# A change to a kernel

A Trainium2 kernel in raw Bass for eight cores. Each change is traced through the code before it is run; then its result is given, and at the end why.

## The inputs

From the reference program:

~~~python
D_MODEL = 1024
BATCH = 1
SEQ = 1024
DEPTH = 1
CHUNK = 64
Q_BLOCK = 128
EPS = 1e-6
A_HEADS = 8
A_HEAD_DIM = 64
A_Q_LORA = 256
A_KV_LORA = 256
IDX_HEADS = 8
IDX_DIM = 64
IDX_TOPK_MAX = 256
ATTN_SCALE = A_HEAD_DIM ** -0.5
IDX_SCALE = (IDX_HEADS * IDX_DIM) ** -0.5
B_HEADS = 4
B_HEAD_DIM = 128
B_QK = B_HEADS * B_HEAD_DIM
CONV_WIDTH = 4
REL_BUCKETS = 32
REL_MAX_DIST = 128
MEM_LEN = 256
X_HEADS = 4
X_HEAD_DIM = 128
P_HEADS = 8
N_KEYS = 128
N_EXPERTS = N_KEYS * N_KEYS
P_TOPK = 16
P_QDIM = 256
P_TOKEN_BLOCK = 128
COL_WIDTHS = (A_Q_LORA, A_KV_LORA, IDX_DIM, IDX_HEADS, B_QK, B_QK, B_QK, B_QK, B_HEADS, B_HEADS)
IN_COLS = sum(COL_WIDTHS)
MIX_WIDTH = A_HEADS * A_HEAD_DIM + B_HEADS * B_HEAD_DIM
kernel_name = 'hybrid_dsa_gdn_peer_block'
~~~

The reference program's inputs, by name, type and shape, before any split over the cores:

~~~text
x: float32 [1, 1024, 1024]
mem: float32 [1, 256, 1024]
g_mix: float32 [1, 1024]
w_in: float32 [1, 1024, 2640]
g_cq: float32 [1, 256]
g_ckv: float32 [1, 256]
g_kidx: float32 [1, 64]
w_uq: float32 [1, 256, 8, 64]
w_iq: float32 [1, 256, 8, 64]
w_uk: float32 [1, 256, 8, 64]
w_uv: float32 [1, 256, 8, 64]
rel_bias: float32 [32, 8]
conv_w: float32 [1, 4, 1536]
A_log: float32 [1, 4]
dt_bias: float32 [1, 4]
g_onorm: float32 [1, 128]
w_out: float32 [1, 1024, 1024]
g_cross: float32 [1, 1024]
g_mem: float32 [1, 1024]
wq_x: float32 [1, 1024, 4, 128]
wk_x: float32 [1, 1024, 4, 128]
wv_x: float32 [1, 1024, 4, 128]
wo_x: float32 [1, 4, 128, 1024]
g_ffn: float32 [1, 1024]
w_pq: float32 [1, 1024, 8, 256]
sub_keys: float32 [1, 8, 2, 128, 128]
u_emb: float32 [1, 16384, 1024]
v_emb: float32 [1, 16384, 1024]
g_final: float32 [1024]
~~~

## The kernel

This version passes the check below. Parts that the changes do not touch are left out, as marked.

~~~python
from contextlib import ExitStack, contextmanager
import math
import numpy as np
import concourse.bass as bass
from concourse import mybir
P = 128
CORES = 8
D_MODEL, SEQ = 1024, 1024
NT = SEQ // P
OWN = NT - 1
DK = D_MODEL // P
CHUNK = 64
EPS = 1e-6
A_HEADS, A_DIM, A_LORA = 8, 64, 256
IDX_HEADS, IDX_DIM, TOPK = 8, 64, 256
B_HEADS, B_DIM = 4, 128
B_QK = B_HEADS * B_DIM
CONV = 4
MEM, X_HEADS, X_DIM = 256, 4, 128
P_HEADS, N_KEYS, P_TOPK = 8, 128, 16
N_EXPERTS = N_KEYS * N_KEYS
REL_BUCKETS, REL_MAX_DIST = 32, 128
NEAR = 2 * P
NREL = 3 * P
COL_IDX = 2 * A_LORA
COL_QKV = COL_IDX + IDX_DIM + IDX_HEADS
COL_Z = COL_QKV + 3 * B_QK
COL_AB = COL_Z + B_QK
IN_COLS = COL_AB + 2 * B_HEADS
L_IDX = A_LORA
L_W = L_IDX + IDX_DIM
# ... lines 32 to 42 stand in the diff
INADMISSIBLE = -2e30
F32 = mybir.dt.float32
U32 = mybir.dt.uint32
F32R = mybir.dt.float32r
ALU = mybir.AluOpType
ACT = mybir.ActivationFunctionType
AX = mybir.AxisListType
# ... lines 50 to 55 left out
class Order:
    def __init__(self, eng, sem, base=0):
        self.eng, self.sem, self.base, self.n = eng, sem, base, 0
    def then(self, ins):
        self.n += 1
        ins.then_inc(self.sem, 1)
        self.eng.wait_ge(self.sem, self.base + self.n)
def bcast(ap, axis, n):
    shape = list(ap.shape)
    shape.insert(axis, n)
    return ap.unsqueeze(axis).to_broadcast(shape)
def wait(eng, sem, value):
    if not isinstance(value, int) or value > 0:
        eng.wait_ge(sem, value)
# ... lines 70 to 74 left out
        last = pe.matmul(out, lhsT=ll, rhs=rh, start=False, stop=(k == chunks - 1))
    return last
def inputs(nc, a, hT, hL, lat, cq, ssq, zs, xkT, xv, ident, loads):
# ... lines 78 to 84 left out
    with ExitStack() as ctx:
        sb = lambda n, sh, dt=F32: ctx.enter_context(nc.sbuf_tensor(n, sh, dt))
# ... lines 87 to 116 left out
        def memory_load(eng, j):
            if j >= 2:
                eng.wait_ge(s["kv_mm"], j - 1)
# ... lines 120 to 153 left out
        def _(pe):
            def turn(n):
                pe.wait_ge(s["scaled"], n + 1)
                if n >= 2:
                    if n - 2 < MT:
                        pe.wait_ge(s["turned"], n - 1)
                    else:
                        pe.wait_ge(s["lowed"], n - 1 - MT)
                for k in range(DK):
                    last = pe.transpose(pst[:, n % 2, k * P:(k + 1) * P], rows[:, n % NB, k * P:(k + 1) * P], ident)
                last.then_inc(s["transposed"], 1)
# ... lines 165 to 185 left out
        def _(act):
# ... lines 187 to 199 left out
            def turn(n):
                if n + 1 < N and n != MT - 1:
                    roots(n + 1)
                if n == MT + 1:
                    high(0)
                if n == N - 3:
                    high(1)
                act.wait_ge(s["transposed"], n + 1)
                out = memT[:, :, toks(n)] if n < MT else hT[:, :, toks(tiles[n - MT])]
                act.activation(out, pst[:, n % 2, :].rearrange("p (k n) -> p k n", k=DK), ACT.Copy).then_inc(s["turned"], 1)
                if n == MT - 1:
                    roots(n + 1)
# ... lines 212 to 292 left out
def project_delta(nc, a, hT, hL, wc, nat, qn, ident, score, top8, adm):
# ... lines 294 to 305 left out
    with ExitStack() as ctx:
        sb = lambda n, sh, dt=F32: ctx.enter_context(nc.sbuf_tensor(n, sh, dt))
        wch, wcl = sb("pj_wch", [P, 2, DK, P], F32R), sb("pj_wcl", [P, 2, DK, P], F32R)
        conv = sb("pj_conv", [P, 2, SEQ])
        square = sb("pj_square", [P, NT, P])
# ... lines 311 to 318 left out
        before = lambda c: sum(len(parts_of(i)) for i in range(c))
# ... lines 320 to 365 left out
        def _(act):
            def chunk_high(c):
                if c >= 2:
                    act.wait_ge(s[f"wc_loaded{c % 2}"], 16 * (c // 2))
                    act.wait_ge(s["chunk_done"], before(c - 1))
                act.activation(wch[:, c % 2], wc[:, c % 2], ACT.Copy).then_inc(s["wc_high"], 1)
            def token_major_out(c):
                src = pst[:, c % 2, :].rearrange("p (t n) -> p t n", t=NT)
                if normed[c]:
                    wait(act, s["squared"], normed_to(c) - 1)
                for i, part in enumerate(parts_of(c)):
                    act.wait_ge(s["nat_done"], before(c) + i + 1)
                    tiles = slice(part.start // P, part.stop // P)
                    if not normed[c]:
                        act.activation(nat[:, tiles, B_HEADS + chunks[c][1], :], src[:, tiles], ACT.Copy).then_inc(s["value_staged"], 1)
# ... lines 381 to 385 left out
            def last_tap(c, i):
                act.wait_ge(s["chunk_done"], before(c) + i + 1)
                if c >= 2:
                    act.wait_ge(s["nat_done"], before(c - 1))
                part = parts_of(c)[i]
                src = slice(QT - P, QT) if is_q[c] else part
                act.activation(conv[:, c % 2, part], psn[:, c % 2, src], ACT.Copy, scale=cw[:, place[c], CONV - 1:CONV]).then_inc(s["tap_done"], 1)
            def silu(c, i):
                act.wait_ge(s["conv_done"], before(c) + i + 1)
# ... lines 395 to 431 left out
        def _(dve):
            order = Order(dve, s["conv_step"])
            rounds = top_rounds(dve, order, score, top8, adm, range(ROUNDS_FIRST, ROUNDS_LAST))
            def fill(n):
                for _ in range(n):
                    next(rounds, None)
            def stage_out(c):
# ... lines 439 to 445 left out
                else:
                    dve.tensor_tensor(nat[:, :, chunks[c][1], :], src, bcast(rinv[:, r, :], 2, P), ALU.mult).then_inc(s["key_staged"], 1)
# ... lines 448 to 450 left out
            for c in range(CH):
                for i, part in enumerate(parts_of(c)):
                    fill(FILLS[c][i])
                    dve.wait_ge(s["tap_done"], before(c) + i + 1)
                    for tap in reversed(range(CONV - 1)):
# ... lines 456 to 458 left out
                        else:
                            first = max(part.start, back)
                            out, src = conv[:, c % 2, first:part.stop], psn[:, c % 2, first - back:part.stop - back]
                        ins = dve.scalar_tensor_tensor(out, src, cw[:, place[c], tap:tap + 1], out, ALU.mult, ALU.add)
                        if tap:
                            order.then(ins)
# ... lines 465 to 470 left out
            for turned in range(last_long(CH), CH):
                stage_out(turned)
            fill(TOPK)
def shape_constants():
    i = np.arange(P)
    same = (i[:, None] // CHUNK) == (i[None, :] // CHUNK)
    j_le_i = i[:, None] <= i[None, :]
# ... lines 478 to 484 stand in the diff
    large = exact + (np.log(np.maximum(n, exact).astype(np.float32) / np.float32(exact)) / np.float32(math.log(REL_MAX_DIST / exact)) * np.float32(half - exact)).astype(np.int32)
    bucket = np.where(rel > 0, half, 0) + np.where(n < exact, n, np.minimum(large, half - 1))
    b = np.arange(REL_BUCKETS)[:, None]
    relhot = (b == bucket[None, :]).astype(np.float32) - (b == half - 1).astype(np.float32)
    f = lambda z: np.ascontiguousarray(z).astype(np.float32)
# ... lines 490 to 499 stand in the diff
    m = np.zeros((P, SEQ), np.float32)
    m[:, :(CORES - 1 - core) * P] = INADMISSIBLE
    m[:CHUNK, SEQ - CHUNK:] = INADMISSIBLE
    return m
def prepare(nc, a, lat, cq, ssq, relb, gains, consts, tri, adm, keysT, qT, latT, score, top8, gatings, early):
    beta, g, eg, etail, dch, beg = gatings
    H, B = IDX_HEADS, B_HEADS
    with ExitStack() as ctx:
        sb = lambda n, sh, dt=F32: ctx.enter_context(nc.sbuf_tensor(n, sh, dt))
# ... lines 509 to 514 left out
        widx = sb("sp_widx", [P, H])
        dtb, alog = sb("sp_dtb", [P, B]), sb("sp_alog", [P, B])
        size, soft, gate, sums = sb("sp_size", [P, NT, B]), sb("sp_soft", [P, NT, B]), sb("sp_gate", [P, NT, B]), sb("sp_sums", [P, 4, NT, B])
# ... lines 518 to 548 left out
        def _(act):
            act.wait_ge(s["eps_ready"], 1)
            act.activation(root[:, 0:NT + 1], ssq[:, 0:NT + 1], ACT.Sqrt, bias=epst[:, 0:1], scale=1.0 / A_LORA)
            act.activation(root[:, NT + 1:], ssq[:, NT + 1:], ACT.Sqrt, bias=epst[:, 0:1], scale=1.0 / IDX_DIM).then_inc(s["rooted"], 1)
            for i, (src, tiles, gain, out) in enumerate(banks):
                act.wait_ge(s["transposed"], i + 1)
                act.activation(out, ps[:, i % USED, 0:len(tiles) * P], ACT.Copy, scale=gains[:, gain:gain + 1]).then_inc(s["lat_ready"], 1)
            def gates():
                act.activation(beta[:, :, :], lat[:, :, L_B:L_B + B], ACT.Sigmoid).then_inc(s["beta_ready"], 1)
                act.wait_ge(s["rows_loaded"], 32)
                act.activation(alog[:, :], alog[:, :], ACT.Exp).then_inc(s["alog_done"], 1)
# ... lines 560 to 562 left out
                act.activation(soft[:, :, :], size[:, :, :], ACT.Exp, scale=-1.0).then_inc(s["negexp_done"], 1)
# ... lines 564 to 571 left out
                act.activation(dch[:, :, :, :], sums[:, 2:4], ACT.Exp).then_inc(s["exps_done"], 1)
# ... lines 573 to 581 left out
            for i in range(index_from, nj):
                name, lhsT, rhs, width, out, scale, needs = jobs[i]
                act.wait_ge(s["proj_mm"], i + 1)
                act.activation(out, ps[:, 4 + (i - index_from) % 3, 0:width], ACT.Copy, scale=scale).then_inc(s["evac"], 1)
        @block.tensor
        def _(pe):
            pe.matmul(ps[0:A_HEADS, USED, 0:NREL], lhsT=relb[:, :], rhs=consts["relhot"], start=True, stop=True).then_inc(s["bias_mm"], 1)
# ... lines 589 to 595 left out
            def job(i):
                name, lhsT, rhs, width, out, scale, needs = jobs[i]
                pe.wait_ge(s[name], 16)
                bank = early_bank(i) if i < index_from else 4 + (i - index_from) % 3
                pe.wait_ge(s["lat_ready"], max(needs, bank + 1))
# ... lines 601 to 629 left out
        def _(dve):
# ... lines 631 to 640 left out
            for half in range(2):
                ts = slice(half * 4, half * 4 + 4)
                dve.tensor_tensor(lat[:, ts, 0:A_LORA], lat[:, ts, 0:A_LORA], bcast(rinv[:, ts], 2, A_LORA), ALU.mult).then_inc(s["normed"], 1)
# ... lines 644 to 646 left out
            dve.tensor_tensor(gate[:, :, :], lat[:, :, L_A:L_A + B], row(dtb), ALU.add).then_inc(s["dt_added"], 1)
# ... lines 648 to 651 left out
            def gates():
                dve.wait_ge(s["negexp_done"], 1)
                dve.tensor_scalar(soft[:, :, :], soft[:, :, :], 1.0, None, ALU.add).then_inc(s["plus_one_done"], 1)
# ... lines 655 to 657 left out
                dve.scalar_tensor_tensor(soft[:, :, :], gate[:, :, :], 0.0, soft[:, :, :], ALU.max, ALU.add).then_inc(s["soft_ready"], 1)
# ... lines 659 to 664 left out
                dve.tensor_copy(sums[:, :, :, :].rearrange("p a t h -> p (a t h)"), ps[:, USED, 0:4 * NT * B]).then_inc(s["sums_ready"], 1)
                dve.wait_ge(s["sums_ready"], 1)
                dve.tensor_copy(g[:, :, :], sums[:, 0])
                dve.tensor_tensor(etail[:, :, :], sums[:, 1], sums[:, 0], ALU.subtract).then_inc(s["tail_ready"], 1)
# ... lines 669 to 678 left out
            for h in range(H):
                dve.wait_ge(s["relu_done"], h + 1)
                dve.scalar_tensor_tensor(score, dots_[:, h % 3, :], widx[:, h:h + 1], score if h else adm, ALU.mult, ALU.add).then_inc(s["relu_used"], 1)
                dve.wait_ge(s["relu_used"], h + 1)
                next(steps, None)
            for _ in top_rounds(dve, order, score, top8, adm, range(ROUNDS_FIRST)):
                pass
def mixers(nc, a, heads, gatings, nat, qn, zs, score, top8, adm, mix, spare, consts, late):
# ... lines 687 to 712 stand in the diff
        psS = ps[:, 4:6, :].rearrange("p a n -> p (a n)")
        psO = ps[:, 7, :]
# ... lines 715 to 725 stand in the diff
            sp.dma_start(shifted.rearrange("p (h c) -> p h c", h=H), bass.AP(a["bias_rows"].tensor, 0, [[1, P], [NREL, H], [1, NEAR]])).then_inc(s["shifted_loaded"], 16)
            sp.dma_start(gon[:, :], a["g_onorm"].partition_broadcast(P)).then_inc(s["gon_loaded"], 16)
            keys_place, tile_places = late
            sp.wait_ge(s["k_mm"], NT)
            for t, (dst, src) in enumerate(tile_places):
                sp.wait_ge(s["side_ready"], t + 1)
                sp.dma_start(dst, src).then_inc(s["late"], 16)
            sp.wait_ge(s["dots_mm"], H)
# ... lines 734 to 736 left out
        def _(pe):
            def dots(h):
                if h >= 1:
                    pe.wait_ge(s["logit_done"], h)
                for c in range(0, SEQ, 512):
                    last = pe.matmul(psS[:, c:c + 512], lhsT=qT[rows_of(h), h // 2, :], rhs=keysT[rows_of(h), h // 2, c:c + 512], start=True, stop=True)
                last.then_inc(s["dots_mm"], 1)
            def each(out, lhsT, rhs):
                for h in range(B):
                    last = pe.matmul(out[:, h], lhsT=lhsT(h), rhs=rhs(h), start=True, stop=True)
                return last
            row_bank, kk_bank = (bank[5], bank[7]), (bank[6], bank[3])
            def k_transposed(t):
                for h in range(B):
                    last = pe.transpose(bank[4][:, h], nat[:, t, h, :], ident)
                last.then_inc(s["k_mm"], 1)
                wait(pe, s["dexp_ready"], t - 1)
                for h in range(B):
                    last = pe.matmul(row_bank[t % 2][:, h], lhsT=g[:, t, h:h + 1].to_broadcast([P, P]), rhs=ident, start=True, stop=True)
                last.then_inc(s["row_mm"], 1)
            k_transposed(0)
            for t in range(NT):
                pe.wait_ge(s["kT_ready"], t + 1)
                if t + 1 < NT:
                    k_transposed(t + 1)
                wait(pe, s["m_ready"], t - 1)
                each(kk_bank[t % 2], lambda h: kT_[:, t % 2, h, :], lambda h: kT_[:, t % 2, h, :]).then_inc(s["kk_mm"], 1)
# ... lines 764 to 766 left out
            pe.wait_ge(s["dexp_ready"], NT)
# ... lines 768 to 771 left out
            pe.wait_ge(s["m_ready"], NT)
            each(bank[6], lambda h: qT_[:, h, :], lambda h: kT_[:, OWN % 2, h, :]).then_inc(s["qk_mm"], 1)
            pe.wait_ge(s["shifted_loaded"], 16)
            for j in range(4):
                last = pe.matmul(ps[:, j, :], lhsT=consts["flip"], rhs=shifted[:, j * 512:(j + 1) * 512], start=True, stop=True)
            last.then_inc(s["bias_mm"], 1)
            pe.wait_ge(s["intra_ready"], 1)
            for h in range(B):
                last = pe.transpose(bank[4][:, h], intra[:, h, :], ident)
            last.then_inc(s["intraT_mm"], 1)
            def transpose_probs(n, half):
                pe.wait_ge(s["exp_done"], n + 1)
                wait(pe, s["prob_ready"], 2 * n + half)
                for j in range(HALF_T):
                    last = pe.transpose(bank[6][:, j], logit[n % 2][:, (half * HALF_T + j) * P:(half * HALF_T + j + 1) * P], ident)
                last.then_inc(s["prob_mm"], 1)
            def weigh_values(n):
                pe.wait_ge(s["prob_ready"], 2 * n + 2)
                if n == 0:
                    pe.wait_ge(s["v_ready"], NT)
# ... lines 792 to 818 stand in the diff
            def carry_v(t, c):
                r = slice(c * CHUNK, (c + 1) * CHUNK)
                pe.wait_ge(s["wT_ready"], t + 1)
                pe.wait_ge(s["state_ready"], 2 * t + c + 1)
                for h in range(B):
                    last = pe.matmul(bank[3][r, h], lhsT=wT[:, h, r], rhs=state[:, c, h, :], start=True, stop=True)
                last.then_inc(s["vp_mm"], 1)
            def carry_state(t, c):
                r = slice(c * CHUNK, (c + 1) * CHUNK)
                pe.wait_ge(s["vnew_ready"], 2 * t + c + 1)
                if t < OWN or c == 0:
                    for h in range(B):
                        last = pe.matmul(bank[3][:, h], lhsT=ktail[r, t % 2, h, :], rhs=vnew[r, h, :], start=True, stop=True)
                    last.then_inc(s["kv_mm"], 1)
# ... lines 833 to 885 stand in the diff
                act.wait_ge(s["k_mm"], t + 1)
                if t >= 2:
                    act.wait_ge(s["kk_mm"], t - 1)
                act.activation(kT_[:, t % 2], bank[4], ACT.Copy).then_inc(s["kT_ready"], 1)
                act.wait_ge(s["dexp_ready"], t + 1)
                act.activation(decay[:, t % 2], decay[:, t % 2], ACT.Exp).then_inc(s["decay_ready"], 1)
            act.wait_ge(s["q_mm"], 1)
            act.activation(qT_[:, :, :], bank[4], ACT.Copy)
            act.activation(qdT[:, :, :], bank[5], ACT.Copy).then_inc(s["qT_ready"], 1)
            act.wait_ge(s["bias_mm"], 1)
            act.activation(near[:, :, :].rearrange("p h c -> p (h c)"), ps[:, 0:4, :].rearrange("p a n -> p (a n)"), ACT.Copy).then_inc(s["near_ready"], 1)
            act.wait_ge(s["intraT_mm"], 1)
            act.activation(intraT[:, :, :], bank[4], ACT.Copy).then_inc(s["intraT_ready"], 1)
            for t in range(NT):
                act.wait_ge(s["v_mm"], t + 1)
                act.activation(v[:, t, :], ps[:, 6 + t % 2, :], ACT.Copy).then_inc(s["v_ready"], 1)
            def probs_out(n, half):
                act.wait_ge(s["prob_mm"], 2 * n + half + 1)
# ... lines 904 to 940 stand in the diff
                    pool.wait_ge(s["dexp_ready"], t - 1)
                pool.tensor_tensor(dmg[:, t % 2], bcast(dmask, 1, B), wide(g, t), ALU.add).then_inc(s["dmg_ready"], 1)
            def weighed(t):
                pool.wait_ge(s["decay_ready"], t + 1)
                if t >= 2:
                    pool.wait_ge(s["m_ready"], t - 1)
                pool.tensor_tensor(dstr[:, t % 2], decay[:, t % 2], wide(beta, t), ALU.mult).then_inc(s["dstr_ready"], 1)
# ... lines 948 to 953 left out
            def spread(t):
                e = t % 2
                if t >= 2:
                    pool.wait_ge(s["uw_mm"], t - 1)
                elif t == 0:
                    pool.wait_ge(s["bias_mm"], 1)
                mask = bcast(consts["submask"].rearrange("p (b j) -> p b j", b=NSUB), 1, B)
                for w in range(2):
                    own = subinv[:, w, :, t * B:(t + 1) * B].rearrange("p j h -> p h j")
                    last = pool.tensor_tensor(inv[:, e, w].rearrange("p h (b j) -> p h b j", b=NSUB), bcast(own, 2, NSUB), mask, ALU.mult)
                last.then_inc(s["inv_spread"], 1)
                pool.tensor_tensor(vb[:, e], nat[:, t, B:], wide(beta, t), ALU.mult)
                pool.tensor_tensor(kbg[:, e], nat[:, t, 0:B], wide(beg, t), ALU.mult)
# ... lines 967 to 978 stand in the diff
        @block.vector
        def _(dve):
            order = Order(dve, s["vorder"])
            def decay_logs(t):
                dve.wait_ge(s["dmg_ready"], t + 1)
                dve.wait_ge(s["row_mm"], t + 1)
                if t >= 2:
                    dve.wait_ge(s["dstr_ready"], t - 1)
                dve.tensor_tensor(decay[:, t % 2], dmg[:, t % 2], (bank[5], bank[7])[t % 2], ALU.subtract).then_inc(s["dexp_ready"], 1)
            rounds = top_rounds(dve, order, score, top8, adm, range(ROUNDS_LAST, TOPK // 8))
            def fill(n):
                for _ in range(n):
                    next(rounds, None)
            fill(3)
            decay_logs(0)
            for t in range(NT):
                if t + 1 < NT:
                    decay_logs(t + 1)
                fill(1 if t % HALF_T < HALF_T - 1 else 0)
# ... lines 998 to 1053 stand in the diff
                if h >= 2:
                    dve.wait_ge(s["prob_mm"], 2 * (h - 1))
                dve.tensor_tensor(logit[h % 2], psS, score, ALU.add).then_inc(s["logit_done"], 1)
            def largest(h):
                x = logit[h % 2]
# ... lines 1059 to 1089 stand in the diff
            dve.wait_ge(s["orinv_ready"], 1)
            dve.tensor_tensor(mix[:, W4:].rearrange("p (h n) -> p h n", n=P), o[:, :, :], bcast(orinv[:, :], 2, P), ALU.mult)
def inverse_root(pool, order, out, squares, power):
    order.then(pool.tensor_tensor(out, squares[:, 0:1], squares[:, 1:2], ALU.add))
    order.then(pool.tensor_scalar(out, out, 1.0 / D_MODEL, EPS, ALU.mult, ALU.add))
    order.then(pool.tensor_tensor(out, out, power, ALU.pow))
def cross_attention(nc, mix, x, w, ident, first, first_loaded, late, late_loaded, wq, wo, kT, v, gain_cross, gain_ffn, places, outT, squares_out):
    H, SCALE = X_HEADS, X_DIM ** -0.5
    HALF_K = DK // 2
    with ExitStack() as ctx:
        sb = lambda n, sh: ctx.enter_context(nc.sbuf_tensor(f"ca_{n}", sh, F32))
        xqT = sb("xqT", [P, H, P])
        oT = sb("oT", [P, H, P])
        mixT, xT = (places[0][:, i] for i in range(2))
        prob = places[1][:, 0, :].rearrange("p (h n) -> p h n", h=H)
        probT = places[1][:, 1, :].rearrange("p (h m n) -> p h m n", h=H, m=2)
        junk = places[2]
        largest, nmax, rsum, rinv = (sb(n, [P, H]) for n in ("largest", "nmax", "rsum", "rinv"))
# ... lines 1108 to 1116 left out
        def _(sp):
            sp.dma_start(*first).then_inc(first_loaded, 16)
# ... lines 1119 to 1121 left out
        def _(pe):
# ... lines 1123 to 1133 left out
            for half in range(2):
                for k in range(DK):
                    last = pe.matmul(ps[:, 2 + half, :], lhsT=mixT[:, k, :], rhs=half_of(w[:, k, :], half), start=(k == 0), stop=(k == DK - 1))
                last.then_inc(s["y_mm"], 1)
# ... lines 1138 to 1157 left out
            last.then_inc(s["o_mm"], 1)
            pe.wait_ge(s["oT_ready"], 1)
            pe.wait_ge(first_loaded, 16)
            for half in range(2):
                for h in range(H):
                    last = pe.matmul(ps[:, 2 + half, :], lhsT=oT[:, h, :], rhs=half_of(wo[:, h, :], half), start=(h == 0), stop=(h == H - 1))
                last.then_inc(s["y_mm"], 1)
            turn_x(1)
        @block.scalar
        def _(act):
            def squares(norm, sums):
                for half in range(2):
                    act.wait_ge(s["added"], 2 * norm + half + 1)
                    act.activation(junk[:, half, :], half_of(x, half), ACT.Square, accum_out=sums[:, half:half + 1]).then_inc(s["squared"], 1)
            act.wait_ge(s["mix_turned"], 1)
            act.activation(mixT[:, 0:HALF_K, :], by_k(ps[:, 0, :]), ACT.Copy).then_inc(s["mix_evac"], 1)
            squares(0, ssq)
            act.wait_ge(s["q_mm"], 1)
            act.activation(xqT[:, :, :], by_k(ps[:, 4, :]), ACT.Copy).then_inc(s["q_ready"], 1)
            act.wait_ge(s["max_ready"], 1)
            for h in range(H):
                act.activation(prob[:, h, :], psL[:, h, :], ACT.Exp, bias=nmax[:, h:h + 1], scale=scale[:, 0:1], accum_out=rsum[:, h:h + 1]).then_inc(s["exp_done"], 1)
            act.wait_ge(s["probT_mm"], 1)
            act.activation(probT[:, 0:2, :, :], psT[:, 0:2, :, :], ACT.Copy).then_inc(s["probT_ready"], 1)
            act.wait_ge(s["o_mm"], 1)
            act.activation(oT[:, :, :], by_k(ps[:, 7, :]), ACT.Copy).then_inc(s["oT_ready"], 1)
            squares(1, squares_out)
        @block.gpsimd
        def _(pool):
# ... lines 1187 to 1190 left out
            pool.tensor_scalar(scale[:, :], scale[:, :], SCALE, 0.0, ALU.mult, ALU.add).then_inc(s["scaled"], 1)
        @block.vector
        def _(dve):
# ... lines 1194 to 1196 left out
            def add(n):
                dve.wait_ge(s["y_mm"], n + 1)
                dve.tensor_tensor(half_of(x, n % 2), half_of(x, n % 2), ps[:, 2 + n % 2, :], ALU.add).then_inc(s["added"], 1)
# ... lines 1200 to 1211 left out
            dve.tensor_scalar(nmax[:, :], largest[:, :], scale[:, 0:1], None, ALU.mult).then_inc(s["max_ready"], 1)
# ... lines 1213 to 1223 left out
def experts(nc, a, x, hT, squares, gain_row, w_pq, keys, consts, final_gain, out, stored, late_loaded, late_count):
    H, K, W = P_HEADS, P_TOPK, 8
# ... lines 1226 to 1229 left out
    ident, iota = consts["ident"], consts["iota"]
    with ExitStack() as ctx:
        sb = lambda n, sh, dt=F32: ctx.enter_context(nc.sbuf_tensor(n, sh, dt))
# ... lines 1233 to 1304 left out
        def _(act):
            def route(h):
# ... lines 1307 to 1309 left out
                act.activation(qT[:, h % 2].rearrange("p i n -> p (i n)"), psq[:, h % 2, 0:2 * P], ACT.Copy).then_inc(s["q_ready"], 1)
# ... lines 1311 to 1313 left out
                act.activation(sc[:, h % 2].rearrange("p i n -> p (i n)"), pss[:, h % 2, 0:2 * P], ACT.Copy).then_inc(s["s_ready"], 1)
                yield
                act.wait_ge(s["expert_ready"], 2 * (h + 1) + 1)
                act.activation(gate[:, h, :], best[:, :], ACT.Exp, bias=nbest[:, :], scale=rinv_x, accum_out=gsum[:, h:h + 1]).then_inc(s["exp_done"], 1)
            def slot(n):
# ... lines 1319 to 1324 left out
                act.activation(weight[:, at], act_[:, at], ACT.Copy, scale=gate[:, n // K, n % K:n % K + 1]).then_inc(s["weighed"], 1)
                act.wait_ge(s["weighed"], n + 1)
                if n >= 2:
                    act.wait_ge(s["y_mm"], n - 1)
                act.activation(diag[:, n % 2, :], ident, ACT.Copy, scale=weight[:, at]).then_inc(s["diag_ready"], 1)
            by_heads(route, slot)
            for half in range(2):
                act.wait_ge(s["y_added"], half + 1)
                act.activation(half_of(junk[:, 0, :], half), half_of(x, half), ACT.Square, accum_out=ssq[:, half:half + 1]).then_inc(s["squared"], 1)
            act.wait_ge(s["gained"], 2)
            act.wait_ge(s["norm_step"], NORM_STEPS)
            act.activation(half_of(y, 1), half_of(y, 1), ACT.Copy, scale=rinv_y).then_inc(s["y_ready"], 1)
            act.wait_ge(s["y_ready"], 1)
            act.dma_start(half_of(out, 1), half_of(y, 1)).then_inc(stored, 16)
        @block.vector
        def _(dve):
            order = Order(dve, s["vorder"])
            def route(h):
                dve.wait_ge(s["s_ready"], h + 1)
                if h >= 1:
                    dve.wait_ge(s["exp_done"], h)
# ... lines 1346 to 1388 left out
                dve.wait_ge(s["exp_done"], h + 1)
# ... lines 1390 to 1394 left out
            def slot(n):
# ... lines 1396 to 1398 left out
                dve.scalar_tensor_tensor(junk[:, n % 2, :], rows[:, n % NB, 0:D_MODEL], 1.0, hrow[:, :], ALU.mult, ALU.mult, accum_out=dot[:, n:n + 1]).then_inc(s["dots_done"], 1)
            by_heads(route, slot)
            for half in range(2):
                dve.wait_ge(s["y_half"], half + 1)
                dve.tensor_tensor(half_of(x, half), half_of(x, half), psY[:, half, :], ALU.add).then_inc(s["y_added"], 1)
            for half in range(2):
                dve.wait_ge(s["y_added"], half + 1)
                dve.tensor_tensor(half_of(y, half), half_of(x, half), half_of(final_gain, half), ALU.mult).then_inc(s["gained"], 1)
            dve.wait_ge(s["gained"], 1)
            dve.wait_ge(s["norm_step"], NORM_STEPS)
            dve.tensor_scalar(half_of(y, 0), half_of(y, 0), rinv_y, None, ALU.mult).then_inc(s["scaled"], 1)
        @block.sync
        def _(sp):
# ... lines 1412 to 1418 stand in the diff
    by_k = lambda n: a[n].rearrange("(k p) c -> p k c", p=P)
    stored, wo_loaded, late_loaded = (nc.alloc_semaphore(n) for n in ("output_stored", "wo_loaded", "late_loaded"))
    with ExitStack() as ctx:
        def sb(stack, name, shape, dt=F32, side="left"):
            return stack.enter_context(nc.sbuf_tensor(name, shape, dt, side=side))
        small = {n: sb(ctx, f"c_{n}", list(a[f"c_{n}"].shape)) for n in CONSTANTS}
        small |= {n: sb(ctx, f"s_{n}", [P, w]) for n, w in GAINS.items()}
        stream, xkT, xv = sb(ctx, "stream", [P, 1, D_MODEL]), sb(ctx, "xkT", [P, X_HEADS, MEM]), sb(ctx, "xv", [P, MEM // P, 512])
        consts = {n: whole(t) for n, t in small.items()}
        ident = consts["ident"]
        with ExitStack() as front:
            zs = sb(front, "zs", [P, B_QK])
            gatings = [sb(front, n, [P, NT, B_HEADS]) for n in ("beta", "g", "eg", "etail")] + [sb(front, "dch", [P, 2, NT, B_HEADS]), sb(front, "beg", [P, NT, B_HEADS])]
            with ExitStack() as normed:
                hT, hL = sb(normed, "mixT", [P, DK, SEQ], F32R, "right"), sb(normed, "mixL", [P, DK, SEQ], F32R, "right")
                with ExitStack() as latents:
# ... lines 1435 to 1443 left out
                    with nc.sbuf_tensor("c_tri", [P, 4, P], F32) as tri:
# ... lines 1445 to 1462 left out
def kernel(**inputs):
# ... lines 1464 to 1467 left out
    shared = {
        "mem": g["mem"][0], "w_in": g["w_in"][0],
        "g_mix_row": g["g_mix"][0], "g_cross": column(g["g_cross"][0]), "g_mem_row": g["g_mem"][0], "g_ffn": column(g["g_ffn"][0]), "g_ffn_row": g["g_ffn"][0],
        "g_lat": np.stack([*g["g_cq"][0].reshape(2, P), *g["g_ckv"][0].reshape(2, P), np.tile(g["g_kidx"][0], 2)], 1),
# ... lines 1472 to 1496 left out
~~~

## The check

Each version is built for the chip and then run in the instruction-level simulator with its race detector on. The run must end, and the outputs must be finite and agree with the reference within bounds. A version can fail by a data race, a semaphore race, a deadlock, NaN or inf, wrong values, a read of memory that it has not written, or a refusal by the build. The simulator fills memory that was never written with NaN and refuses most reads of bytes that still belong to an earlier tile.

## Change 1, to the kernel above

~~~diff
--- before.py
+++ after.py
@@ -32,11 +32,10 @@
 L_A = L_W + IDX_HEADS
 L_B = L_A + B_HEADS
 N_LAT = L_B + B_HEADS
-SUB = 16
+SUB = 32
 NSUB = P // SUB
 HALF_T = NT // 2
-SQUARE = 2 * SUB
-assert SQUARE == NT * B_HEADS == 32
+assert SUB == NT * B_HEADS and 2 * SUB == CHUNK
 ROUNDS_FIRST, ROUNDS_LAST = 4, 25
 MASKED = -1e30
 TAKEN = -3e38
@@ -478,7 +477,6 @@
     even = np.repeat((i < CHUNK)[:, None], P, 1)
     tri = np.stack([same & j_le_i, same, even, ~even], 1)
     lower = same & (i[:, None] >= i[None, :])
-    lev = [(i[:, None] // (2 * b) == i[None, :] // (2 * b)) & (i[:, None] // b % 2 == 1) & (i[None, :] // b % 2 == 0) for b in (SUB, 2 * SUB)]
     rel = np.arange(NREL) - (NEAR - 1)
     half, exact = REL_BUCKETS // 2, REL_BUCKETS // 4
     n = np.abs(rel)
@@ -490,10 +488,7 @@
     return {
         "ident": f(np.eye(P)), "flip": f(np.eye(P)[::-1]), "tri": f(tri),
         "dmask": f(np.where(lower, 0, MASKED)),
-        "levT": f(np.stack([z.T for z in lev], 1)),
-        "first": f((i % SQUARE < SUB)[:, None]),
         "submask": f(i[:, None] // SUB == i[None, :] // SUB),
-        "subeye": f(np.broadcast_to(np.eye(SUB).reshape(1, -1), (P, SUB * SUB))),
         "relhot": f(relhot), "iota": f(np.broadcast_to(i[None, :], (P, P))),
     }
 def admissible(core):
@@ -687,26 +682,24 @@
     H, B, W4 = A_HEADS, B_HEADS, B_HEADS * P
     keysT, qT, latT, w_uv, v = heads
     beta, g, eg, etail, dch, beg = gatings
-    ident, dmask, levT = (consts[n] for n in ("ident", "dmask", "levT"))
+    ident, dmask = (consts[n] for n in ("ident", "dmask"))
     with ExitStack() as ctx:
         sb = lambda n, sh, dt=F32: ctx.enter_context(nc.sbuf_tensor(n, sh, dt))
-        subinv, near = sb("mx_subinv", [P, 2, SUB, SQUARE]), sb("mx_near", [P, H, NEAR])
+        subinv, near = sb("mx_subinv", [P, 2, SUB, SUB]), sb("mx_near", [P, H, NEAR])
         nmax, rsum, ainv = sb("mx_nmax", [P, H]), sb("mx_rsum", [P, H]), sb("mx_ainv", [P, H])
         m, rows = sb("mx_m", [P, NT, B, P]), sb("mx_rows", [P, 2, 2, B, P])
         dmg = rows[:, 1]
         probT = rows[:, :, :, :, :].rearrange("p a b h n -> p a (b h) n")
         decay, dstr, kT_, ktail, kbg = (sb(f"mx_{n}", [P, 2, B, P]) for n in ("decay", "dstr", "kT", "ktail", "kbg"))
         vb = kT_
-        blocks, sub = sb("mx_blocks", [P, SUB, SQUARE]), sb("mx_sub", [P, SUB, 2, SUB])
-        subT, subtmp = sb("mx_subT", [P, 2, SUB, 2, SUB]), sb("mx_subtmp", [P, SUB, 2, SUB])
+        sub, subT, subtmp = sb("mx_sub", [P, SUB, SUB]), sb("mx_subT", [P, 2, SUB, SUB]), sb("mx_subtmp", [P, SUB * SUB // 4])
         inv = spare.rearrange("p e (w h) n -> p e w h n", w=2)
-        cT = sb("mx_cT", [P, 2, B, P])
-        logit = [z[:, :, :, :].rearrange("p e h n -> p (e h n)") for z in (decay, dstr)]
+        logit = [two[:, :, :, :].rearrange("p e h n -> p (e h n)") for two in (decay, dstr)]
         shifted = spare.rearrange("p e k n -> p (e k n)")
-        y, u, wT, vnew = (sb(f"mx_{n}", [P, B, P]) for n in ("y", "u", "wT", "vnew"))
+        z, u, wT, vnew = (sb(f"mx_{n}", [P, B, P]) for n in ("z", "u", "wT", "vnew"))
         state = sb("mx_state", [P, 2, B, P])
         qd, qT_, qdT = (sb(f"mx_{n}", [P, B, P]) for n in ("qd", "qT_", "qdT"))
-        intra, intraT, o = y, qT_, qd
+        intra, intraT, o = z, qT_, qd
         square, gon = sb("mx_square", [P, P]), sb("mx_gon", [P, P])
         oss, orinv, power = sb("mx_oss", [P, B]), sb("mx_orinv", [P, B]), sb("mx_power", [P, B])
         ps = ctx.enter_context(nc.psum_tensor("mx_ps", [P, 8, 512], F32))
@@ -715,11 +708,11 @@
         bank = [ps[:, i, :].rearrange("p (h n) -> p h n", h=B) for i in range(8)]
         s = ctx.enter_context(phase(nc, "mix",
             "gon_loaded shifted_loaded bias_mm near_ready late vorder porder v_mm v_ready dots_mm logit_done max_ready exp_done prob_mm prob_ready out_mm "
-            "k_mm kT_ready dmg_ready row_mm dexp_ready decay_ready dstr_ready kk_mm m_ready blocks_ready eye_ready sub_ready subinv_ready subinv_turned "
+            "k_mm kT_ready dmg_ready row_mm dexp_ready decay_ready dstr_ready kk_mm m_ready eye_ready sub_ready lower_ready subinv_ready subinv_turned "
             "inv_spread side_ready qd_ready q_mm qT_ready qk_mm intra_ready intraT_mm intraT_ready "
-            "mT_mm c_ready y_mm y_ready x_mm inv_merged invT_merged uw_mm wT_ready u_ready vp_mm vnew_ready kv_mm state_decayed state_ready o_mm oss_ready orinv_ready zg_ready"))
+            "z_mm z_ready x_mm invT_merged uw_mm wT_ready u_ready vp_mm vnew_ready kv_mm state_ready o_mm oss_ready orinv_ready zg_ready"))
         block = ctx.enter_context(nc.Block())
-        wide = lambda z, t: bcast(z[:, t, :], 2, P)
+        wide = lambda each, t: bcast(each[:, t, :], 2, P)
         rows_of = lambda h: slice(h % 2 * A_DIM, (h % 2 + 1) * A_DIM)
         @block.sync
         def _(sp):
@@ -792,27 +785,15 @@
                 for j in range(NT):
                     last = pe.matmul(psO[:, n * A_DIM:(n + 1) * A_DIM], lhsT=probT[:, n % 2, j, :], rhs=v[:, j, n * A_DIM:(n + 1) * A_DIM], start=(j == 0), stop=(j == NT - 1))
                 last.then_inc(s["out_mm"], 1)
-            def turn(t):
-                for h in range(B):
-                    last = pe.transpose(bank[0][:, h], m[:, t, h, :], ident)
-                last.then_inc(s["mT_mm"], 1)
-            def merge_y(t, level):
-                if level == 0:
-                    pe.wait_ge(s["c_ready"], t + 1)
-                    pe.wait_ge(s["inv_spread"], t + 1)
-                else:
-                    pe.wait_ge(s["inv_merged"], t + 1)
-                each(bank[0], lambda h: cT[:, level, h, :], lambda h: inv[:, t % 2, 0, h, :]).then_inc(s["y_mm"], 1)
-            def merge_x(t, level):
-                pe.wait_ge(s["y_ready"], 2 * t + level + 1)
+            def merge_z(t):
+                pe.wait_ge(s["inv_spread"], t + 1)
+                each(bank[0], lambda h: m[:, t, h, :], lambda h: inv[:, t % 2, 1, h, :]).then_inc(s["z_mm"], 1)
+            def merge_x(t):
+                pe.wait_ge(s["z_ready"], t + 1)
                 wait(pe, s["u_ready"], t)
-                wait(pe, s["invT_merged"], 2 * t + level)
-                last = each(bank[2], lambda h: y[:, h, :], lambda h: inv[:, t % 2, 1, h, :])
-                if level == 0:
-                    last = each(bank[1], lambda h: inv[:, t % 2, 1, h, :], lambda h: y[:, h, :])
-                last.then_inc(s["x_mm"], 1)
+                each(bank[2], lambda h: inv[:, t % 2, 0, h, :], lambda h: z[:, h, :]).then_inc(s["x_mm"], 1)
             def chunk_uw(t):
-                pe.wait_ge(s["invT_merged"], 2 * t + 2)
+                pe.wait_ge(s["invT_merged"], t + 1)
                 pe.wait_ge(s["side_ready"], t + 1)
                 each(bank[1], lambda h: kbg[:, t % 2, h, :], lambda h: inv[:, t % 2, 1, h, :])
                 each(bank[2], lambda h: inv[:, t % 2, 1, h, :], lambda h: vb[:, t % 2, h, :]).then_inc(s["uw_mm"], 1)
@@ -833,53 +814,47 @@
             def own_outputs(c):
                 r = slice(c * CHUNK, (c + 1) * CHUNK)
                 pe.wait_ge(s["vnew_ready"], 2 * OWN + c + 1)
-                pe.wait_ge(s["logit_done"], H)
                 for h in range(B):
-                    pe.matmul(bank[4][r, h], lhsT=qdT[:, h, r], rhs=state[:, c, h, :], start=True, stop=False)
-                    last = pe.matmul(bank[4][r, h], lhsT=intraT[r, h, r], rhs=vnew[r, h, :], start=False, stop=True)
+                    pe.matmul(bank[0][r, h], lhsT=qdT[:, h, r], rhs=state[:, c, h, :], start=True, stop=False)
+                    last = pe.matmul(bank[0][r, h], lhsT=intraT[r, h, r], rhs=vnew[r, h, :], start=False, stop=True)
                 last.then_inc(s["o_mm"], 1)
             for t in range(NT):
                 if t >= 2:
                     pe.wait_ge(s["v_ready"], t - 1)
-                if t == 2:
-                    pe.wait_ge(s["near_ready"], 1)
-                    turn(0)
                 for k in range(2):
                     last = pe.matmul(ps[:, 6 + t % 2, :], lhsT=latT[:, k, t * P:(t + 1) * P], rhs=w_uv[:, k, :], start=(k == 0), stop=(k == 1))
                 last.then_inc(s["v_mm"], 1)
             pe.wait_ge(s["intraT_ready"], 1)
-            dots(0)
-            for t in range(NT + 1):
-                here, before = t < NT, t >= 1
+            pe.wait_ge(s["near_ready"], 1)
+            pe.wait_ge(s["lower_ready"], NSUB)
+            for t in range(NT + 2):
+                here, before, new, old = t < NT, 1 <= t <= NT, 1 <= t <= H, t >= 2
                 if here:
-                    merge_y(t, 0)
+                    merge_z(t)
                 if before:
                     carry_v(t - 1, 0)
+                if new:
+                    dots(t - 1)
                 if here:
-                    if before:
-                        dots(t)
-                    merge_x(t, 0)
+                    merge_x(t)
                 if before:
                     carry_state(t - 1, 0)
-                    transpose_probs(t - 1, 0)
-                if here:
-                    merge_y(t, 1)
+                if old:
+                    transpose_probs(t - 2, 0)
                 if before:
                     carry_v(t - 1, 1)
                     if t == NT:
                         own_outputs(0)
-                    transpose_probs(t - 1, 1)
+                if old:
+                    transpose_probs(t - 2, 1)
                 if here:
-                    merge_x(t, 1)
+                    chunk_uw(t)
                 if before:
                     carry_state(t - 1, 1)
                     if t == NT:
                         own_outputs(1)
-                    weigh_values(t - 1)
-                if t + 1 < NT:
-                    turn(t + 1)
-                if here:
-                    chunk_uw(t)
+                if old:
+                    weigh_values(t - 2)
         @block.scalar
         def _(act):
             for t in range(NT):
@@ -904,37 +879,35 @@
                 if n >= 2:
                     act.wait_ge(s["out_mm"], n - 1)
                 act.activation(probT[:, n % 2, half * HALF_T:(half + 1) * HALF_T, :], bank[6], ACT.Copy).then_inc(s["prob_ready"], 1)
-            def y_out(t, l):
-                act.wait_ge(s["y_mm"], 2 * t + l + 1)
-                act.activation(y[:, :, :], bank[0], ACT.Copy).then_inc(s["y_ready"], 1)
-            for t in range(NT + 1):
+            def own_squares():
+                act.wait_ge(s["o_mm"], 2)
+                for h in range(B):
+                    if h >= 1:
+                        act.wait_ge(s["oss_ready"], h)
+                    act.activation(square[:, :], bank[0][:, h], ACT.Square, accum_out=oss[:, h:h + 1]).then_inc(s["oss_ready"], 1)
+            for t in range(NT + 2):
                 if t < NT:
-                    y_out(t, 0)
-                if t >= 1:
-                    probs_out(t - 1, 0)
+                    act.wait_ge(s["z_mm"], t + 1)
+                    act.activation(z[:, :, :], bank[0], ACT.Copy).then_inc(s["z_ready"], 1)
+                if t == NT + 1:
+                    own_squares()
+                if t >= 2:
+                    probs_out(t - 2, 0)
+                    probs_out(t - 2, 1)
                 if t < NT:
-                    y_out(t, 1)
-                if t >= 1:
-                    probs_out(t - 1, 1)
-                if t < NT:
-                    act.wait_ge(s["max_ready"], t + 1)
-                    act.activation(logit[t % 2], logit[t % 2], ACT.Exp, bias=nmax[:, t:t + 1], accum_out=rsum[:, t:t + 1]).then_inc(s["exp_done"], 1)
                     act.wait_ge(s["uw_mm"], t + 1)
                     act.activation(wT[:, :, :], bank[1], ACT.Copy).then_inc(s["wT_ready"], 1)
                     act.activation(u[:, :, :], bank[2], ACT.Copy).then_inc(s["u_ready"], 1)
-            act.wait_ge(s["o_mm"], 2)
-            for h in range(B):
-                if h >= 1:
-                    act.wait_ge(s["oss_ready"], h)
-                act.activation(square[:, :], bank[4][:, h], ACT.Square, accum_out=oss[:, h:h + 1]).then_inc(s["oss_ready"], 1)
+                if 1 <= t <= H:
+                    act.wait_ge(s["max_ready"], t)
+                    act.activation(logit[(t - 1) % 2], logit[(t - 1) % 2], ACT.Exp, bias=nmax[:, t - 1:t], accum_out=rsum[:, t - 1:t]).then_inc(s["exp_done"], 1)
         @block.gpsimd
         def _(pool):
             order = Order(pool, s["porder"])
             pool.memset(power[:, :], -0.5)
-            eye = consts["subeye"].rearrange("p (i j) -> p i j", i=SUB)
-            for b in range(2):
-                last = pool.tensor_copy(subT[:, 0, :, b], eye)
-            last.then_inc(s["eye_ready"], 1)
+            eye = subT[:, 0].rearrange("p j i -> p (j i)")
+            order.then(pool.memset(eye, 0.0))
+            pool.memset(eye[:, 0:SUB * SUB:SUB + 1], 1.0).then_inc(s["eye_ready"], 1)
             pool.tensor_tensor(qd[:, :, :], qn[:, :, :], wide(eg, OWN), ALU.mult).then_inc(s["qd_ready"], 1)
             def decays(t):
                 if t >= 2:
@@ -967,12 +940,16 @@
                 if t >= 2:
                     pool.wait_ge(s["kv_mm"], 2 * (t - 1))
                 pool.tensor_tensor(ktail[:, e], nat[:, t, 0:B], wide(etail, t), ALU.mult).then_inc(s["side_ready"], 1)
+            pool.wait_ge(s["sub_ready"], NSUB)
+            for r in range(0, P, SUB):
+                pool.memset(m[r:r + SUB, :, :, r:r + SUB].rearrange("p t h j -> p (t h) j"), 0.0).then_inc(s["lower_ready"], 1)
+            pool.wait_ge(s["lower_ready"], NSUB)
             pool.wait_ge(s["subinv_turned"], 1)
             for t in range(NT):
                 spread(t)
             pool.wait_ge(s["gon_loaded"], 16)
-            z = zs.rearrange("p (h n) -> p h n", h=B)
-            pool.tensor_tensor(z, z, bcast(gon[:, :], 1, B), ALU.mult).then_inc(s["zg_ready"], 1)
+            zg = zs.rearrange("p (h n) -> p h n", h=B)
+            pool.tensor_tensor(zg, zg, bcast(gon[:, :], 1, B), ALU.mult).then_inc(s["zg_ready"], 1)
             pool.wait_ge(s["oss_ready"], B)
             order.then(pool.tensor_scalar(orinv[:, :], oss[:, :], 1.0 / B_DIM, EPS, ALU.mult, ALU.add))
             pool.tensor_tensor(orinv[:, :], orinv[:, :], power[:, :], ALU.pow).then_inc(s["orinv_ready"], 1)
@@ -998,56 +975,41 @@
                 dve.wait_ge(s["dstr_ready"], t + 1)
                 dve.wait_ge(s["kk_mm"], t + 1)
                 dve.tensor_tensor(m[:, t], (bank[6], bank[3])[t % 2], dstr[:, t % 2], ALU.mult).then_inc(s["m_ready"], 1)
-                if t % HALF_T == HALF_T - 1:
-                    dve.wait_ge(s["m_ready"], t + 1)
-                    half = slice((t + 1 - HALF_T) * B, (t + 1) * B)
-                    for r in range(0, P, SQUARE):
-                        rows_ = slice(r, r + SQUARE)
-                        pair = [m[rows_, t + 1 - HALF_T:t + 1, :, c:c + SUB].rearrange("p t h j -> p (t h) j") for c in (r, r + SUB)]
-                        dve.scalar_tensor_tensor(blocks[rows_, :, half].rearrange("p j n -> p n j"), pair[0], consts["first"][rows_, :], pair[1], ALU.mult, ALU.add).then_inc(s["blocks_ready"], 1)
-            dve.wait_ge(s["blocks_ready"], 2 * (P // SQUARE))
-            dve.transpose(sub[:, :, :, :].rearrange("p j s i -> p (j s i)"), blocks[:, :, :].rearrange("p j n -> p (j n)")).then_inc(s["sub_ready"], 1)
+            dve.wait_ge(s["m_ready"], NT)
+            for r in range(0, P, SUB):
+                square_of = m[r:r + SUB, :, :, r:r + SUB].rearrange("p t h j -> p j (t h)")
+                dve.transpose(sub[r:r + SUB], square_of).then_inc(s["sub_ready"], 1)
             dve.memset(state[:, 0], 0.0).then_inc(s["state_ready"], 1)
             dve.wait_ge(s["qk_mm"], 1)
             dve.tensor_tensor(intra[:, :, :], bank[6], decay[:, OWN % 2], ALU.mult).then_inc(s["intra_ready"], 1)
             dve.wait_ge(s["intra_ready"], 1)
-            dve.wait_ge(s["sub_ready"], 1)
+            dve.wait_ge(s["sub_ready"], NSUB)
             dve.wait_ge(s["eye_ready"], 1)
             T = subT[:, 0]
             for j in range(SUB - 1):
-                tmp = subtmp[:, 0:j + 1, :, j + 1:]
-                order.then(dve.tensor_tensor(tmp, bcast(sub[:, j, :, j + 1:], 1, j + 1), bcast(T[:, 0:j + 1, :, j], 3, SUB - 1 - j), ALU.mult))
-                order.then(dve.tensor_tensor(T[:, 0:j + 1, :, j + 1:], T[:, 0:j + 1, :, j + 1:], tmp, ALU.subtract))
-            dve.tensor_copy(subT[:, 1], T.rearrange("p j s i -> p i s j")).then_inc(s["subinv_ready"], 1)
+                done, rest = j + 1, SUB - 1 - j
+                tmp = subtmp[:, 0:done * rest].rearrange("p (a i) -> p a i", a=done)
+                order.then(dve.tensor_tensor(tmp, bcast(sub[:, j, j + 1:], 1, done), bcast(T[:, 0:done, j], 2, rest), ALU.mult))
+                order.then(dve.tensor_tensor(T[:, 0:done, j + 1:], T[:, 0:done, j + 1:], tmp, ALU.subtract))
+            dve.tensor_copy(subT[:, 1], T.rearrange("p j i -> p i j")).then_inc(s["subinv_ready"], 1)
             dve.wait_ge(s["subinv_ready"], 1)
             for w in range(2):
-                last = dve.transpose(subinv[:, w].rearrange("p j n -> p (j n)"), subT[:, w].rearrange("p j s i -> p (j s i)"))
+                last = dve.transpose(subinv[:, w].rearrange("p j n -> p (j n)"), subT[:, w].rearrange("p j i -> p (j i)"))
             last.then_inc(s["subinv_turned"], 1)
-            def between(t):
-                dve.wait_ge(s["mT_mm"], t + 1)
-                for level in range(2):
-                    last = dve.tensor_tensor(cT[:, level], bank[0], bcast(levT[:, level, :], 1, B), ALU.mult)
-                last.then_inc(s["c_ready"], 1)
-            def merge(t, level):
-                e = t % 2
-                dve.wait_ge(s["x_mm"], 2 * t + level + 1)
-                if level == 0:
-                    dve.tensor_tensor(inv[:, e, 0], inv[:, e, 0], bank[1], ALU.subtract).then_inc(s["inv_merged"], 1)
-                else:
-                    dve.wait_ge(s["invT_merged"], 2 * t + 1)
-                dve.tensor_tensor(inv[:, e, 1], inv[:, e, 1], bank[2], ALU.subtract).then_inc(s["invT_merged"], 1)
+            def merge(t):
+                dve.wait_ge(s["x_mm"], t + 1)
+                dve.tensor_tensor(inv[:, t % 2, 1], inv[:, t % 2, 1], bank[2], ALU.subtract).then_inc(s["invT_merged"], 1)
             def carry_v(t, c):
                 r = slice(c * CHUNK, (c + 1) * CHUNK)
                 dve.wait_ge(s["vp_mm"], 2 * t + c + 1)
                 dve.wait_ge(s["u_ready"], t + 1)
                 dve.tensor_tensor(vnew[r, :, :], u[r, :, :], bank[3][r], ALU.subtract).then_inc(s["vnew_ready"], 1)
-                if t < OWN or c == 0:
-                    dve.tensor_tensor(state[:, 1 - c], state[:, c], bcast(dch[:, c, t, :], 2, P), ALU.mult).then_inc(s["state_decayed"], 1)
             def carry_state(t, c):
                 if t < OWN or c == 0:
-                    dve.wait_ge(s["state_decayed"], 2 * t + c + 1)
                     dve.wait_ge(s["kv_mm"], 2 * t + c + 1)
-                    dve.tensor_tensor(state[:, 1 - c], state[:, 1 - c], bank[3], ALU.add).then_inc(s["state_ready"], 1)
+                    for h in range(B):
+                        last = dve.scalar_tensor_tensor(state[:, 1 - c, h], state[:, c, h], dch[:, c, t, h:h + 1], bank[3][:, h], ALU.mult, ALU.add)
+                    last.then_inc(s["state_ready"], 1)
                     dve.wait_ge(s["state_ready"], 2 * t + c + 2)
             def logits(h):
                 dve.wait_ge(s["dots_mm"], h + 1)
@@ -1059,31 +1021,25 @@
                 dve.wait_ge(s["logit_done"], h + 1)
                 order.then(dve.tensor_tensor(x[:, SEQ - NEAR:], x[:, SEQ - NEAR:], near[:, h, :], ALU.add))
                 dve.tensor_reduce(nmax[:, h:h + 1], x, AX.X, ALU.max, negate=True).then_inc(s["max_ready"], 1)
-            between(0)
-            fill(TOPK)
             dve.wait_ge(s["near_ready"], 1)
             for t in range(NT + 1):
                 here, before = t < NT, t >= 1
                 if before:
                     carry_v(t - 1, 0)
-                if here:
-                    logits(t)
-                    merge(t, 0)
-                if before:
+                    fill(TOPK)
+                    logits(t - 1)
                     carry_state(t - 1, 0)
                 if here:
-                    largest(t)
+                    merge(t)
                 if before:
                     carry_v(t - 1, 1)
-                if here:
-                    merge(t, 1)
-                if before:
+                    largest(t - 1)
                     carry_state(t - 1, 1)
-                if t + 1 < NT:
-                    between(t + 1)
+                else:
+                    fill(4)
             dve.wait_ge(s["zg_ready"], 1)
             dve.wait_ge(s["oss_ready"], B)
-            order.then(dve.tensor_tensor(o[:, :, :], bank[4], zs.rearrange("p (h n) -> p h n", h=B), ALU.mult))
+            order.then(dve.tensor_tensor(o[:, :, :], bank[0], zs.rearrange("p (h n) -> p h n", h=B), ALU.mult))
             dve.wait_ge(s["out_mm"], H)
             order.then(dve.reciprocal(ainv[:, :], rsum[:, :]))
             dve.tensor_tensor(mix[:, 0:W4].rearrange("p (h d) -> p h d", h=H), psO.rearrange("p (h d) -> p h d", h=H), bcast(ainv[:, :], 2, A_DIM), ALU.mult)
@@ -1412,7 +1368,7 @@
             sp.wait_ge(s["scaled"], 1)
             sp.dma_start(half_of(out, 0), half_of(y, 0)).then_inc(stored, 16)
             sp.wait_ge(stored, 32)
-CONSTANTS = ("ident", "flip", "relhot", "iota", "dmask", "levT", "submask", "subeye", "first")
+CONSTANTS = ("ident", "flip", "relhot", "iota", "dmask", "submask")
 GAINS = {"g_cross": DK, "g_ffn": DK, "g_lat": 5}
 def hybrid_block(nc, a, out):
     whole = lambda t: t[tuple(slice(None) for _ in t.shape)]
~~~

### Trace

1. Hunks in order.
 - Constants: SUB 16→32, NSUB 8→4, SQUARE dropped; the assert is 32 == 8·4 and 64 == CHUNK, both true.
 - shape_constants: lev, levT, first and subeye go; submask now has 32-wide blocks.
 - Buffers: blocks and cT go; sub, subT and subtmp are reshaped; y is renamed z.
 - Semaphores: lower_ready, z_mm and z_ready are new; mT_mm, c_ready, inv_merged, y_*, blocks_ready and state_decayed go.
 - PE: merge_z (bank 0), merge_x (bank 2), chunk_uw waiting on invT_merged t+1, own_outputs moved from bank 4 to bank 0, and a loop of NT+2 trips with attention one trip later and chunk_uw ahead of carry_state(t-1, 1).
 - ACT: loop of NT+2 trips, own_squares at t = 9.
 - Pool: memset identity; memset zero of the diagonal squares of m.
 - DVE: four direct transposes, 32-step substitution, one merge, fused state update, reordered loop.
 - CONSTANTS shortened.

2. Algebra of the inverse. Is one merge level enough? A 64-row chunk holds two 32-row blocks, so with C the off-diagonal block the inverse is D − D·C·D. `merge_z` gives m^T·inv1 = C^T·D^T once the diagonal squares of m are zero. `merge_x` gives inv0^T·z = D^T·C^T·D^T, and `inv[:, t % 2, 1]` minus that is the wanted transpose. chunk_uw reads only index 1. The result is right.

3. Substitution and layout. `square_of` is [32, j, (t h)], so each 32×32 transposed block gives sub[n, j, i] = m[i, j] of problem n within its quadrant. T starts as identity: `eye[:, 0:SUB * SUB:SUB + 1]` hits 0, 33, …, 1023, which is 32 elements. At step j, tmp uses (j+1)(31−j) elements, at most 16·16 = 256 = SUB·SUB/4. The last trip, j = 30, uses 31·1. subinv[:, 0] comes out as X and subinv[:, 1] as its transpose, and `spread` picks columns t·4 to t·4+3, matching n = (t h). Indices agree. The Trainium skill gives VectorE transposes as 32×32 blocks; it does not say whether a strided three-dimensional operand is taken, so a small build risk remains.

4. Could the zeroing of m overtake its readers? Pool waits `sub_ready, NSUB`, reached after all four transposes; PE waits `lower_ready, NSUB` before merge_z. Each memset touches its own quadrant. Closed on both sides.

5. Bank 0. The bias matmul result in banks 0–3 is read by ACT, and PE waits `near_ready` before the loop. merge_z(t) overwrites bank 0 after merge_x(t−1) waited on z_ready t. own_outputs at t = 8 follows merge_x(7), which waited on z_ready 8. DVE reads bank 0 only after `oss_ready, B`. No collision there.

6. Banks 1, 2 and 3. merge_x(t) waits `u_ready, t`, so ACT has drained bank 2; chunk_uw(t) waits invT_merged t+1, so DVE has read bank 2. Bank 1 was drained before wT_ready t. Bank 3 alternates vp and kv with vnew_ready and state_ready between. These hold.

7. Can the loop hang? Trip t = 1: PE merge_z(1), carry_v(0,0) needing wT_ready 1 and state_ready 1, dots(0), merge_x(1) needing z_ready 2, then carry_state(0,0). DVE: vnew, fill, logits(0), state, merge(1), vnew, largest(0). ACT: z, wT/u(1), exp(0). Trip t = 5: transpose_probs(3,0) needs exp_done 4, given by ACT at t = 4, and prob_ready 6, given by probs_out(2,·) at t = 4. Trip t = 8: transpose_probs(6,1) needs prob_ready 13, given by ACT at t = 8 before own_squares. At t = 9 ACT needs o_mm 2, which PE issues at t = 8. No cycle appears.

8. The single-buffered SBUF tiles wT, u, vnew and z under the new order. Writes: `act.activation(wT…)` and `act.activation(u[:, :, :], bank[2], ACT.Copy)` after `uw_mm, t + 1`. Reader of wT is PE carry_v(t−1, 1), which PE issues before chunk_uw(t); matmuls start and complete in program order, as the Trainium skill's TensorE page states. So wT is safe.

9. Reader of u is DVE: `dve.tensor_tensor(vnew[r, :, :], u[r, :, :], bank[3][r], ALU.subtract)`. Is the read of u(t−1), c = 1, finished before ACT writes u(t)? In the earlier order PE ran carry_state(t−1, 1), waiting `vnew_ready, 2 * t + c + 1` with t−1, i.e. 2t, and only later chunk_uw(t). That wait made uw_mm t+1 follow the read. Now chunk_uw(t) is issued first.

10. Trip t = 1 with values. DVE runs merge(1), making invT_merged 2, and only then carry_v(0, 1): waits vp_mm 2 and u_ready 1, reads u rows 64–127. PE after carry_v(0, 1) goes to chunk_uw(1), waiting invT_merged 2 and side_ready 2, and raises uw_mm to 2. ACT at t = 1: waits z_mm 2, writes z; no probs_out because t < 2; waits uw_mm 2; writes wT, then all 128 rows of u.

11. Does any other wait close this? side_ready 2 comes from Pool spread(1), where t < 2 skips both WAR waits; even for t ≥ 2 its `kv_mm, 2 * (t - 1)` covers only trips through t−2. invT_merged 2 marks the DVE instruction before the read, so it does not show that read complete. The exp wait on `max_ready` stands after the u write in ACT's trip. PE's wait on vnew_ready 2 is in carry_state(0, 1), after chunk_uw(1). Nothing orders the DVE read of u[64:128] against the ACT write.

12. A middle trip, t = 4: probs_out(2, 1) on ACT waits prob_mm 6, from PE transposes whose newest DVE dependency is state_ready 8, earlier than the read behind vnew_ready 8. The same gap repeats for t = 1 to 7. In time the matmuls of chunk_uw probably let the read go first, so values may survive, but no semaphore requires it.

13. Remaining places. The fused state update reads state[c], writes state[1−c], and waits kv_mm and its own state_ready; PE readers of state[1−c] precede kv in order. logits(h) waits `prob_mm, 2 * (h - 1)` before reusing a logit slot. Removed constants have no remaining printed reader.

14. Weighing: the algebra, banks and waits of the rest hold; the strided transpose is a minor build doubt. The one concrete fault is the unordered read and write of u, present at t = 1 on every run for a detector that follows semaphores. The forecast is a data race.

Verdict before the run: it fails with a data race (chance of passing: 13 in 100).

### Result

The version failed with a data race.

~~~text
RaceCondition: Single-core race (core 0)
WRITE(mx_u) without proper synchronization with prior op READ(mx_u) which is DVE instruction #299, but this WRITE is only synchronized with DVE instructions through #298.
Prior Instruction I-3579 : DVE TensorTensor wait:S[mix_u_ready]>=1 out=[dt.float32@mx_vnew_set+32768:[[512, 64], [1, 512]]] in=[dt.float32@mx_u_set+32768:[[512, 64], [1, 512]], dt.float32@mx_ps_set+263680:[[4096, 64], [1, 512]]] op=AluOpType.subtract  update:S[mix_vnew_ready]++1
Current Instruction I-3126 : ACT Activation out=[dt.float32@mx_u_set:[[512, 128], [1, 512]]] in=[dt.float32@mx_ps_set+1024:[[4096, 128], [1, 512]], 0, 1, 0] func=ActivationFunctionType.Copy  update:S[mix_u_ready]++1
~~~

## Trying a fix

Steps 9 to 11 found it: DVE #299 is the `carry_v(0, 1)` read of `mx_u`, offset 32768 = 64·512, behind `u_ready` 1. ACT I-3126, the trip-1 write of u, is ordered only through #298, consistent with `merge(1)`.

~~~diff
--- before.py
+++ after.py
@@ -898,4 +898,5 @@
                     act.wait_ge(s["uw_mm"], t + 1)
                     act.activation(wT[:, :, :], bank[1], ACT.Copy).then_inc(s["wT_ready"], 1)
+                    wait(act, s["vnew_ready"], 2 * t)
                     act.activation(u[:, :, :], bank[2], ACT.Copy).then_inc(s["u_ready"], 1)
                 if 1 <= t <= H:
~~~

`vnew_ready` reaches 2t when `carry_v(t-1, 1)` has read u, so every ACT rewrite follows its last reader; t = 0 needs no wait. That DVE read needs `u_ready` t, `vp_mm` 2t and `merge(t)`, all issued or raised before ACT blocks, so no cycle forms. PE keeps the new order. The other single buffers and banks recount cleanly. What remains is a second fault hidden behind this one, in left-out lines or in the transposed values. Chance of passing: 84 in 100.

The patched version passed the check.

The patch cures the fault: every rewrite of `u` now waits until both halves of t - 1 are read. The run confirms that no second fault was hidden and that the wait closes no cycle; the patched version was not run on a chip. It gives up only the overlap of the `u` copy with that read, and keeps the PE and DVE order of the change. The other single-buffered tiles, `z`, `wT` and `vnew`, need no such wait.

## Why change 1 failed

The rule is that a write must be ordered after the last read of what it overwrites, and the Trainium skill's architecture overview says that engines order only through semaphores and calls unsynced access a real hazard. Before the change two chains gave that order: PE passed `carry_state(t - 1, 1)`, with its wait on `vnew_ready`, before `chunk_uw(t)`, and DVE ran `carry_v(t - 1, 1)` before `merge(t, 1)`, which released `chunk_uw(t)`. The change removes both: `chunk_uw(t)` now stands before `carry_state(t - 1, 1)`, and `merge(t)` before `carry_v(t - 1, 1)`. The chip is exposed to the same race, but the version was not run on one.

The trace in hindsight. Step 11 decided it: it goes through the waits around ACT's write of `u` and finds that invT_merged 2 "marks the DVE instruction before the read". The other half of the search is step 9, which names the PE wait that used to stand in between.

Recounted, one detail is wrong: step 1 calls the substitution 32-step, but `for j in range(SUB - 1)` makes 31 trips, the last at j = 30 as step 3 has it. Nothing in the forecast rests on it. The counts in step 12 hold: prob_mm 6 for probs_out(2, 1), state_ready 8 from carry_state(3, 0), vnew_ready 8 from carry_v(3, 1).

The doubt in step 3 about the strided `dve.transpose` was a guess. It is settled for the build and the simulator, since the patched version keeps that call and passes. The hang analysis of step 7 is borne out by the same run, with one more ACT wait in the loop. "Values may survive" in step 12 was not tested.

To carry over. When a producer's matmul is moved ahead of a step that waited on another engine's read, or the instruction that releases it is moved ahead of that read, recheck each tile its evacuation overwrites: a remaining semaphore chain must start at the last reader or at a later compute instruction or drain on that engine, not at one before it.
